# A change to a kernel

A Trainium2 kernel in raw Bass. Each change is traced through the code before it is run; then its result is given, and at the end why.

## The inputs

From the reference program:

~~~python
D_MODEL = 1024
BATCH = 1
SEQ = 256
DEPTH = 2
HEAD_DIM = 64
Q_BLOCK = 128
ROPE_THETA = 10000.0
NORM_EPS = 1e-6
A_HEADS = 8
A_KV_HEADS = 2
IDX_HEADS = 4
IDX_DIM = 64
DSA_TOPK = 256
B_HEADS = 8
B_KV_HEADS = 2
SWA_WINDOW = 128
C_HEADS = 8
C_KV_HEADS = 2
CMP_STRIDE = 16
CMP_LEN = 2 * CMP_STRIDE
CMP_HIDDEN = 128
SLC_BLOCK = 64
SLC_TOPN = 16
NSA_WINDOW = 512
D_HEADS = 8
Q_LORA = 256
KV_LORA = 128
NOPE_DIM = 64
ROPE_DIM = 32
V_DIM = 64
N_EVEN = (DEPTH + 1) // 2
N_ODD = DEPTH // 2
AB_SPLITS = (A_HEADS * HEAD_DIM, A_KV_HEADS * HEAD_DIM, A_KV_HEADS * HEAD_DIM, IDX_HEADS * IDX_DIM, IDX_DIM, IDX_HEADS, A_HEADS * HEAD_DIM, B_HEADS * HEAD_DIM, B_KV_HEADS * HEAD_DIM, B_KV_HEADS * HEAD_DIM, B_HEADS * HEAD_DIM)
AB_COLS = sum(AB_SPLITS)
AB_WIDTH = (A_HEADS + B_HEADS) * HEAD_DIM
CD_SPLITS = (C_HEADS * HEAD_DIM,) + (C_KV_HEADS * HEAD_DIM,) * 6 + (C_HEADS * 3, C_HEADS * HEAD_DIM, Q_LORA, KV_LORA, ROPE_DIM, D_HEADS * V_DIM)
DEPTH_2 = 1
N_MOD = 6
def setup_inputs(seed=0):
    out = dict(first_inputs(seed))
    for name, value in second_inputs(seed + 1).items():
        if name != "x":
            out[name + "_2"] = value
    return out
def setup_inputs(seed=0):
    import zlib
    import numpy as np
    out = dict(_drawn_inputs(seed))
    spreads = {}
    factors = {'a_qk_norm': 8.0,
     'a_kidx_norm': 3.982,
     'b_qk_norm': 8.0,
     'b_sinks': 64.0,
     'cd_norm': 4.69,
     'c_q_norm': 8.0,
     'c_k_norm': 8.0,
     'c_cmp_pe': 4.367,
     'd_q_lat_norm': 8.0,
     'd_kv_lat_norm': 7.853,
     'd_nope_norm': 8.0,
     'd_rope_norm': 8.0,
     'norm1_g_2': 40.739,
     'lambda_q1_2': 8.0,
     'lambda_k1_2': 8.0,
     'lambda_q2_2': 3.318,
     'lambda_k2_2': 8.0,
     'subln_g_2': 200.0,
     'pool_scale_2': 4.389,
     'norm2_g_2': 24.718,
     'b_router_group_2': 44.443,
     'b_router_expert_2': 48.363,
     'final_g_2': 25.505}
    for name, (base, spread) in spreads.items():
        noise = np.random.default_rng([zlib.crc32(name.encode()), seed]).standard_normal(out[name].shape)
        drawn = base * np.exp(spread * noise) if base else spread * noise
        out[name] = jnp.asarray(drawn.astype(out[name].dtype))
    for name, factor in factors.items():
        out[name] = (out[name] * factor).astype(out[name].dtype)
    return out
~~~

## The kernel

This version passes the check below. Parts that the changes do not touch are left out, as marked.

~~~python
import math
from contextlib import ExitStack
import numpy as np
import concourse.bass as bass
from concourse import mybir
P = 128
D = 1024
SEQ = 256
NT = SEQ // P
KD = D // P
HD = 64
NEG = -1.0e30
# ... lines 13 to 16 left out
NE = 32
FC = 4
CAP = 32
QUADS = NE // 4
SLOTS = 6
SLOT = 4096
# ... lines 23 to 64 left out
def build(nc, x, ab_w, ab_out_w, cd_w, cmp_w1, cmp_w2, uq_w, ukv_w, cd_out_w, ada_w, ada_b, in_w, pool_mt, pool_w,
          router_w, out_w, norm_rows, gate_w, up_w, down_w, consts, smalls, out):
# ... lines 67 to 69 left out
    with ctx:
# ... lines 71 to 91 left out
        def upto(name, n):
            return sem(name), before_stage.get(name, 0) + n
        def sem(name):
            name = stage_of.get(name, name)
            if name not in made:
                made[name] = ctx.enter_context(nc.semaphore("s_" + name))
            return made[name]
        ring = [sb(f"ring{i}", [P, SLOT]) for i in range(SLOTS)]
# ... lines 100 to 104 left out
        probs = sb("probs", [P, SLOT])
        PB = probs[:, 0:2048].rearrange("p (a n) -> p a n", a=2)
        PTB = probs[:, 2048:4096].rearrange("p (a b n) -> p a b n", a=2, b=2)
# ... lines 108 to 132 left out
        WT = sb("WT", [P, NT, NE])
        banks = ctx.enter_context(nc.psum_tensor("banks", [P, 8, 512], F32))
        bank = [banks[:, i, :] for i in range(8)]
        MK = sb("MK", [P, NT, NE])
        PM = sb("PM", [P, NT, NE])
# ... lines 138 to 243 left out
        def weights(name):
            return ring[index[name] % SLOTS]
# ... lines 246 to 248 left out
        def arrived(eng, name):
            i = index[name]
            eng.wait_ge(*upto(f"slot{i % SLOTS}", level[i]))
        def eslot(j):
            return (E0 + j) % SLOTS
# ... lines 254 to 265 left out
        def expert_weight(e, s, j):
            if isinstance(e, int) and e == 2 and j == 0:
                return lambda k: probs[:, 512 * k:512 * k + 512]
# ... lines 269 to 271 left out
            return lambda k: ring[eslot(3 * s + j)][:, n * k:n * k + n]
        def expert_landed(eng, e, s, i, j):
# ... lines 274 to 278 left out
            slot = eslot(3 * s + j)
            eng.wait_ge(*upto(f"slot{slot}", i * 16 + (loads_of[slot] + 16 - skipped)))
# ... lines 281 to 288 left out
        def gathered_weight(q, s, j):
# ... lines 290 to 294 left out
            if (e, j) == (3, 2):
                homes = [(qt_flat, 1024 + 256 * n) for n in range(4)] + [(MOD[:, 0, :], 256 * n) for n in range(4)]
                homes += [(qt_flat, 3584), (qt_flat, 3840), (mask_words, 0), (quarter_row, 0)]
                homes += [(ring[eslot(5)], 3072 + 256 * n) for n in range(4)]
# ... lines 299 to 302 left out
            if (e, j) == (3, 1):
                home = {at + i: a[:, 512 * i:512 * i + 512] for at, n, a in up3_homes for i in range(n)}
                return lambda k: home[k]
            return expert_weight(e, e % 2, j)
        def gathered_landed(eng, q, s, j):
            slot = eslot(3 * (s % 2) + j)
            if (s, j) == (2, 0):
                eng.wait_ge(*upto("ahead0", q * 16 + 16))
                return
            if not first_quad(q):
                if s == 0 and j < 2:
                    eng.wait_ge(*upto("fifth_early", 96))
                if (s, j) == (0, 0):
                    eng.wait_ge(*upto(f"slot{slot}", q * 16 + (loads_of[slot] + 16)))
                    return
                skipped = 0 if s % 2 == 1 and j == 2 else 1
                eng.wait_ge(*upto(f"slot{slot}", q * 32 + (loads_of[slot] + 16 * (s // 2 + 1 - skipped))))
# ... lines 320 to 326 left out
            eng.wait_ge(*upto(f"slot{slot}", loads_of[slot] + 16 * (e // 2 + 1)))
# ... lines 328 to 337 left out
        def _(sp):
# ... lines 339 to 344 left out
            sp.dma_start(ring[0][:, off:off + n].rearrange("p (k n) -> p k n", k=k), src).then_inc(sem("first_early"), 16)
            for i, (name, parts, _) in enumerate(chunks):
# ... lines 347 to 353 left out
                for off, n, k, src in parts:
                    dst = ring[i % SLOTS][:, off:off + n].rearrange("p (k n) -> p k n", k=k)
                    sp.dma_start(dst, src).then_inc(sem(f"slot{i % SLOTS}"), 16)
# ... lines 357 to 365 left out
            srcs = [lambda e: gate_w[bass.ds(e, 1), :, :].rearrange("e (p k) f -> p (e k) f", k=KD),
                    lambda e: up_w[bass.ds(e, 1), :, :].rearrange("e (p k) f -> p (e k) f", k=KD),
                    lambda e: down_w[bass.ds(e, 1), :, :].rearrange("e (p c) n -> p (e c) n", c=FC)]
            def load_expert(j, e):
                k = KD if j % 3 < 2 else FC
                sp.dma_start(ring[eslot(j)][:, :].rearrange("p (k n) -> p k n", k=k), srcs[j % 3](e))\
                  .then_inc(sem(f"slot{eslot(j)}"), 16)
            def load_third_gate(e):
                sp.dma_start(probs[:, :].rearrange("p (k n) -> p k n", k=KD), srcs[0](e)).then_inc(sem("ahead0"), 16)
# ... lines 375 to 381 left out
            def load_fourth_up(homes):
                for at, n, dst in homes:
                    sp.dma_start(dst.rearrange("p (k n) -> p k n", k=n), up3[:, at:at + n, :]).then_inc(sem("ahead4"), 16)
            def load_first(j):
                s, n = chunks[NFRONT - SLOTS + j][2]
                sp.wait_ge(*upto(s, n))
                load_expert(j, j // 3)
            sp.wait_ge(*upto("shift_moved", 1))
            load_third_up(0)
            load_fourth_down(1, 0, MOD[:, 0, :])
            load_fourth_down(2, 0, qt_flat[:, 3584:4096])
            load_fourth_down(2, 512, mask_words[:, :])
            load_fourth_down(2, 768, quarter_row[:, :])
            sp.wait_ge(*upto("e_rope", NT))
            load_fourth_up(up3_homes[0:2])
            load_first(2)
            load_first(0)
            sp.wait_ge(*upto("ada_s", 12))
            sp.dma_start(extra[:, :].unsqueeze(1), down2[:, 3:4, :]).then_inc(sem("ahead2"), 16)
            load_first(1)
            sp.wait_ge(*upto("pT", U0[4]))
            sp.wait_ge(*upto("pv", U0[4]))
            load_third_gate(2)
            load_fourth_down(0, 0, qt_flat[:, 1024:2048])
            sp.dma_start(Y[:, :, D:2 * D].rearrange("p t (k n) -> p t k n", k=2),
                         gate3[:, 4:8, :].rearrange("p (t k) n -> p t k n", t=2)).then_inc(sem("ahead3"), 16)
            load_first(3)
            sp.wait_ge(*upto("esub", 2))
            sp.dma_start(SMB[:, KD:KD + D].unsqueeze(1), down2[:, 2:3, :]).then_inc(sem("ahead2"), 16)
            sp.wait_ge(*upto("post", U0[4]))
            load_fourth_up(up3_homes[2:])
            load_first(4)
            load_first(5)
            sp.wait_ge(*upto("wout_y", 4))
            load_third_up(1)
            load_third_up(3)
            sp.wait_ge(*upto("moe_xn", NT))
            load_third_up(2)
            sp.wait_ge(*upto("route_mm", NT))
            sp.dma_start(hT_flat.rearrange("p (k n) -> p k n", k=4), gate3[:, 0:4, :]).then_inc(sem("ahead3"), 16)
            sp.wait_ge(*upto("x_in", 2))
            sp.dma_start(X[:, :, :], down2[:, 0:2, :]).then_inc(sem("ahead2"), 16)
            def load_pairs(slot_free):
                for j in (0, 1):
                    slot_free(j, 0)
                    load_expert(j, 4)
                for j in (2, 3, 4, 5):
                    slot_free(j, j // 3)
                    load_expert(j, 2 + j // 3)
                with sp.Fori(2, NE // 2 - 1) as i:
                    for j in (2, 3, 4, 5):
                        slot_free(j, i * 2 + (j // 3 - 2))
                        load_expert(j, i * 2 + j // 3)
                    for j in (0, 1):
                        slot_free(j, i * 2)
                        load_expert(j, i * 2 + 2)
                for j in (2, 3, 4, 5):
                    slot_free(j, NE - 4 + j // 3)
                    load_expert(j, NE - 2 + j // 3)
            def load_gathered(j, e, freed_by):
                sp.wait_ge(*upto("g_down" if j % 3 == 2 else "g_gu", freed_by + 1))
                if e % 4 == 2 and j % 3 == 0:
                    load_third_gate(e)
                else:
                    load_expert(j, e)
            def dense_free(j, e):
                if j % 3 < 2:
                    sp.wait_ge(*upto("gu_mm", e * FC + FC))
                else:
                    sp.wait_ge(*upto("down_mm", e + 1))
            sp.wait_ge(*upto("flag", 1))
            crowded = sp.value_load(crowd[0:1, 0:1], min_val=0, max_val=1)
            with sp.If(crowded == 0):
                for part in range(4):
                    sp.wait_ge(*(upto("part_placed", part + 1) if part < 3 else upto("g_gu", 1)))
                    for j in range(2):
                        dst = ring[eslot(j)][:, 1024 * part:1024 * part + 1024].rearrange("p (k n) -> p k n", k=2)
                        sp.dma_start(dst, srcs[j](4)[:, 2 * part:2 * part + 2, :])\
                          .then_inc(sem("fifth_early" if part < 3 else f"slot{eslot(j)}"), 16)
                load_gathered(2, 4, 0)
# ... lines 462 to 478 stand in the diff
                for half in range(2):
                    sp.dma_start(ring[eslot(5)][:, 2048 * half:2048 * half + 2048].rearrange("p (k n) -> p k n", k=2),
                                 down[:, 2 * half:2 * half + 2, :]).then_inc(sem(f"last_down{half}"), 16)
            with sp.Else():
                load_pairs(dense_free)
            sp.wait_ge(*upto("ahead4", FOURTH))
            sp.dma_start(MOD[:, 0, :].unsqueeze(1), norm_rows[:, 2:3]).then_inc(sem("final_const"), 16)
            for t in range(NT):
                for c in range(2):
                    sp.wait_ge(*upto("out", 2 * t + c + 1))
                    sp.dma_start(out[t * P:(t + 1) * P, 512 * c:512 * c + 512], X[:, t, 512 * c:512 * c + 512])\
                      .then_inc(sem("st"), 16)
            sp.wait_ge(*upto("st", 32 * NT))
        ROOTS = [("ab0", 60, 1), ("ab1", 61, 1), ("abi0", 0, 3), ("abi1", 32, 3), ("abk0", 3, 2), ("abk1", 35, 2),
                 ("abq0", 5, 8), ("abq1", 37, 8), ("aaq0", 13, 8), ("aaq1", 45, 8), ("cd0", 0, 1), ("cd1", 1, 1), ("cdl0", 0, 7), ("cdl1", 8, 7),
                 ("cdq0", 16, 8), ("kc", 32, 2), ("cdq1", 24, 8), ("dh0", 0, 24), ("dh1", 24, 24), ("e10", 0, 1), ("e11", 1, 1),
                 ("esub0", 0, 4), ("esub1", 4, 4), ("moe0", 0, 1), ("moe1", 1, 1),
                 ("fin0", 0, 1), ("fin1", 1, 1)]
        ROOT = {r[0]: i + 1 for i, r in enumerate(ROOTS)}
        @block.gpsimd
        def _(pool):
            pool.memset(mhalf[:, :], -0.5).then_inc(sem("half"), 1)
            pool.wait_ge(*upto("half", 1))
            for n, (name, a, k) in enumerate(ROOTS):
                r = N_CMP if name == "kc" else P
                pool.wait_ge(*upto("ms", n + 1))
                pool.tensor_tensor(rs[0:r, a:a + k], st2[0:r, a:a + k], mhalf[0:r, a:a + k], ALU.pow)\
                    .then_inc(sem("root"), 1)
                if name == "dh1":
                    for t in range(NT):
                        q3 = Dq[t].rearrange("p (h d) -> p h d", h=8)
                        k3 = Dk[:, t, :].rearrange("p (h d) -> p h d", h=8)
                        pool.wait_ge(*upto("l_norm", t + 1))
                        pool.tensor_tensor(q3, q3, small("gain_dq").unsqueeze(1).to_broadcast([P, 8, 96]), ALU.mult)\
                            .then_inc(sem("l_gain"), 1)
                        pool.tensor_tensor(k3[:, :, 0:64], k3[:, :, 0:64],
                                           small("gain_dk").unsqueeze(1).to_broadcast([P, 8, 64]), ALU.mult)\
                            .then_inc(sem("l_gain"), 1)
        @block.scalar
        def _(act):
            def sumsq(src, dst, name, scratch):
                act.activation(scratch, src, ACT.Square, accum_out=dst).then_inc(sem(name), 1)
            def turned_last(t, half):
                act.wait_ge(*upto("mx_T", 2 * t + half + 1))
                act.activation(hT[:, 4 * half:4 * half + 4, t * P:(t + 1) * P],
                               bank[half][:, :].rearrange("p (k n) -> p k n", k=4), ACT.Copy)\
                   .then_inc(sem("mx_Tv" if half else "mx_Ta"), 1)
            def last_squares(t, c):
                n = 2 * t + c
                act.wait_ge(*upto("wout_x", 2 * c + t + 1))
                if c == 1:
                    act.wait_ge(*upto("moe_ss", t + 1))
                act.activation(part((2560, 3072)[t], 512)[:, 0, :], X[:, t, 512 * c:512 * c + 512], ACT.Square, scale=1.0 / 32,
                               accum_out=st[:, n:n + 1]).then_inc(sem("moe_ss"), 1)
            def turned_rows(tag, t, col=None):
                act.wait_ge(*upto(tag + "_T", 2 * t + 1))
                ts = slice(t * P, (t + 1) * P)
                if col is None:
                    act.activation(hT[:, 0:4, ts], bank[4 + 2 * t][:, :].rearrange("p (k n) -> p k n", k=4), ACT.Copy)\
                       .then_inc(sem(tag + "_Ta"), 1)
                    return
                a = SM[col][0]
                for k in range(4):
                    ins = act.activation(hT[:, k, ts], bank[4 + 2 * t][:, k * P:(k + 1) * P], ACT.Copy,
                                         scale=SMB[:, a + k:a + k + 1])
                ins.then_inc(sem(tag + "_Ta"), 1)
            def evac_cols(tag, total, own=None):
                for c in range(-(-total // 512)):
                    n = min(512, total - 512 * c)
                    act.wait_ge(*upto(tag + "_mm", 2 * c + 1))
                    act.activation(Y[:, 0, 512 * c:512 * c + n], win_bank(c, 0)[:, 0:n], ACT.Copy)\
                       .then_inc(sem(tag + "_Pa"), 1)
                    if own is not None and c >= own:
                        act.wait_ge(*upto(tag + "_Pv", c))
                        act.wait_ge(*upto(tag + "_mm", 2 * c + 2))
                        act.activation(Y[:, 1, 512 * c:512 * c + n], win_bank(c, 1)[:, 0:n], ACT.Copy)\
                           .then_inc(sem(tag + "_Pv"), 1)
                    yield c
            def squares_of_x(name, t, at=0):
                sumsq(X[:, t, :], st[:, at + t:at + t + 1], name + "_ss", Y[:, t, D:2 * D])
# ... lines 559 to 736 left out
                if n % 4 == 3:
                    take_cd(5, n // 4, 7)
            attention(1, after=output_gate, early=turned_compressed)
            for t in range(NT):
                act.wait_ge(*upto("cdin_Pv" if t else "cdin_Pa", 6))
                act.activation(cd_columns(5, t), cd_columns(5, t), ACT.Silu).then_inc(sem("cd_z"), 1)
            for j in range(0, 8, 2):
                act.wait_ge(*upto("dq_T", j + 1))
                act.activation(QT[0:96, 2 * j:2 * j + 2, :], bank[4 + j % 4][0:96, :], ACT.Copy)\
                   .then_inc(sem("dq_Ta"), 1)
            attention(2)
            for t in range(NT):
                turned_rows("cdm", t)
            act.wait_ge(*upto("lam", 2))
            act.activation(lam[:, 2:4], lam[:, 0:2], ACT.Exp).then_inc(sem("lam_e"), 1)
            for t in range(NT):
                act.wait_ge(*upto("cdout_x", 3 + t))
                squares_of_x("e1", t)
                turned_rows("e1x", t)
            taken = evac_cols("win", 2048)
            for c in range(3):
                next(taken)
            for j in range(0, 4, 2):
                act.wait_ge(*upto("eq_T", j + 1))
                act.activation(QT[:, 2 * j:2 * j + 2, :], bank[4 + j % 4][:, :], ACT.Copy).then_inc(sem("eq_Ta"), 1)
            def heads_squared(t):
                act.wait_ge(*upto("post", U0[3] + 2 * t + 2))
                act.activation(Y[:, t, 2048:2560], Y[:, t, 0:512], ACT.Square)\
                   .then_inc(sem("esub_sq"), 1)
            e0 = U0[3]
            exp_unit(e0)
            exp_unit(e0 + 1)
            next(taken)
            evac_PT(e0)
            evac_PT(e0 + 1)
            exp_unit(e0 + 2)
            exp_unit(e0 + 3)
            evac_PT(e0 + 2)
            evac_PT(e0 + 3)
            heads_squared(0)
            turned_rows("em", 0)
            heads_squared(1)
            turned_rows("em", 1)
            last_squares(0, 0)
            last_squares(1, 0)
            last_squares(0, 1)
            turned_last(0, 0)
            turned_last(0, 1)
            last_squares(1, 1)
            turned_last(1, 0)
            turned_last(1, 1)
            act.wait_ge(*upto("g_x", 1))
            act.activation(XG[:, 0:4, :], bank[0][:, :].rearrange("p (k n) -> p k n", k=4), ACT.Copy)\
               .then_inc(sem("g_xc"), 1)
            act.wait_ge(*upto("r_n", 1))
            for t in range(NT):
                act.activation(rt[:, t, 3, 16:20], rt[:, t, 1, 0:4], ACT.Exp, bias=rt[:, t, 4, 8:9],
                               accum_out=rt[:, t, 4, 0:1]).then_inc(sem("r_e"), 1)
                act.activation(rt[:, t, 2, 0:32], rt[:, t, 0, 4:36], ACT.Exp, bias=rt[:, t, 4, 9:10]).then_inc(sem("r_e"), 1)
            def silu_gates(e, first=False):
                for c in range(FC):
                    act.wait_ge(*upto("gu_mm", e * FC + (c + 1)))
                    if c == 0 and not first:
                        act.wait_ge(*upto("hid", e * FC))
                    act.activation(sig[:, c, :], bank[c][:, 0:SEQ], ACT.Silu).then_inc(sem("hid_e"), 1)
            def take_tokens(q, half):
                act.wait_ge(*upto("g_x", 2 * q + half + 1))
                act.wait_ge(*upto("g_gu", 4 * q))
                act.activation(XG[:, 4 * half:4 * half + 4, :],
                               bank[3 * half][:, :].rearrange("p (k n) -> p k n", k=4), ACT.Copy).then_inc(sem("g_xc"), 1)
            def gathered_silu(e):
                act.wait_ge(*upto("g_gu", e + 1))
                if e > 0:
                    act.wait_ge(*upto("g_hid", e))
                act.activation(SIG, bank[1][0:64, 0:256], ACT.Silu).then_inc(sem("g_sig"), 1)
            def take_hidden(e):
                act.wait_ge(*upto("g_ht", e + 1))
                if e > 0:
                    act.wait_ge(*upto("g_down", e))
                act.activation(HG, hidden_psum(e // 4)[:, 0:128], ACT.Copy).then_inc(sem("g_hc"), 1)
# ... lines 817 to 824 stand in the diff
                            take_tokens(e // 4 + 1, half)
                for b in range(4):
                    act.wait_ge(*upto("sums", b + 1))
                    act.activation(Y[:, b // 2, D + 512 * (b % 2):D + 512 * (b % 2) + 512], bank[4 + b][:, :], ACT.Square,
                                   scale=1.0 / 32, accum_out=st[:, b:b + 1]).then_inc(sem("sum_ss"), 1)
            with act.Else():
                act.wait_ge(*upto("ahead4", FOURTH))
                silu_gates(0, True)
                with act.Fori(1, NE) as e:
                    silu_gates(e)
                for t in range(NT):
                    act.wait_ge(*upto("res", t + 1))
                    squares_of_x("fin", t)
        @block.vector
        def _(v):
            count = {}
            def go(ins, name):
                ins.then_inc(sem(name), 1)
                count[name] = count.get(name, 0) + 1
            def link(ins, name="dve"):
                go(ins, name)
                v.wait_ge(*upto(name, count[name]))
            roots = [0]
            def means(k, scale, rws=P, a=0, eps=EPS):
                go(v.tensor_scalar(st2[0:rws, a:a + k], st[0:rws, a:a + k], scale, eps, ALU.mult, ALU.add), "ms")
            def rooted():
                roots[0] += 1
                v.wait_ge(*upto("root", roots[0]))
            def root(k, scale, rws=P):
                means(k, scale, rws)
                rooted()
            def turned_rows(tag, t, col=None):
                v.wait_ge(*upto(tag + "_T", 2 * t + 2))
                dst = hT[:, 4:8, t * P:(t + 1) * P]
                src = bank[5 + 2 * t][:, :].rearrange("p (k n) -> p k n", k=4)
                if col is None:
                    go(v.tensor_copy(dst, src), tag + "_Tv")
                else:
                    a = SM[col][0]
                    go(v.tensor_tensor(dst, src, bc_dim(SMB[:, a + 4:a + 8], 4, P), ALU.mult), tag + "_Tv")
            def evac_cols(tag, total, cs_):
                for c in cs_:
                    n = min(512, total - 512 * c)
                    v.wait_ge(*upto(tag + "_mm", 2 * c + 2))
                    go(v.tensor_copy(Y[:, 1, 512 * c:512 * c + n], win_bank(c, 1)[:, 0:n]), tag + "_Pv")
            def scale_x(name, t, rows_=None):
                v.wait_ge(*upto(name + "_ss", t + 1))
                means(1, 1.0 / D, a=t)
                rooted()
                if rows_ is None:
                    go(v.tensor_scalar(Y[:, t, 0:D], X[:, t, :], rs[:, t:t + 1], None, ALU.mult), name + "_xn")
                else:
                    go(v.scalar_tensor_tensor(out=Y[:, t, 0:D], in0=Y[:, t, 0:D], scalar=rs[:, t:t + 1],
                                              in1=MOD[:, rows_[1], :], op0=ALU.mult, op1=ALU.add), name + "_xn")
            def add_x(tag, j, gate=None, scale=None):
                product = part(0, 512)[:, 0, :] if tag == "wout" else tmp[:, :]
                c, t = j // 2, j % 2
                cols = slice(512 * c, 512 * c + 512)
                v.wait_ge(*upto(tag + "_mm", j + 1))
                src = bank[j % 4][:, :]
                if gate is not None:
                    link(v.tensor_tensor(product, src, MOD[:, gate, cols], ALU.mult))
                    src = product
                link(v.tensor_tensor(X[:, t, cols], X[:, t, cols], src, ALU.add), tag + "_x")
                if scale is not None and tag == "wout":
                    rows = by_chunk(Y[:, t, 0:D]).transpose([0, 2, 1])[:, 64 * c:64 * c + 64, :]
                    link(v.tensor_tensor(rows, by_partition(X[:, t, cols]), by_partition(MOD[:, scale, cols]), ALU.mult),
                         tag + "_y")
                elif scale is not None:
                    link(v.tensor_tensor(Y[:, t, cols], X[:, t, cols], MOD[:, scale, cols], ALU.mult), tag + "_y")
            def add_and_norm(tag, name, turned, gate=None, rows_=None, col=None, beside=lambda n: None):
                scale = None if rows_ is None else rows_[0]
                for j in range(3):
                    add_x(tag, j, gate, scale)
                    beside(j)
                scale_x(name, 0, rows_)
                beside(3)
                turned_rows(turned, 0, col)
                beside(4)
                add_x(tag, 3, gate, scale)
# ... lines 905 to 1424 left out
            def place(t):
                v.wait_ge(*upto("tile_placed", t + 1))
                link(v.tensor_tensor(PM[:, t, :], PM[:, t, :], bank[2][:, NE * t:NE * t + NE], ALU.add))
# ... lines 1428 to 1430 left out
            def weights_of_experts():
# ... lines 1432 to 1437 left out
                link(v.tensor_tensor(WT[:, :, :], WT[:, :, :], inverse.to_broadcast([P, NT, NE]), ALU.mult))
# ... lines 1439 to 1451 left out
            def dense_experts():
# ... lines 1453 to 1467 left out
                with v.Fori(0, NE) as e:
# ... lines 1469 to 1472 left out
                    for j in range(4):
                        t, c = j // 2, j % 2
                        a = yacc[t][:, 512 * c:512 * c + 512]
                        v.scalar_tensor_tensor(out=a, in0=bank[4 + j][:, :], scalar=WT[:, t, bass.ds(e, 1)], in1=a,
                                               op0=ALU.mult, op1=ALU.add).then_inc(sem("acc"), 1)
                v.wait_ge(*upto("acc", 4 * NE))
# ... lines 1479 to 1511 left out
            link(v.tensor_reduce(st[:, 0:1], bank[2][:, 2 * NE:3 * NE], AX.X, ALU.max))
# ... lines 1513 to 1520 left out
            with v.If(crowded == 0):
                for e in range(NE):
                    q = e // 4
                    if e < NE - 1:
                        hidden(e)
                    if e == NE - 2:
                        hidden(NE - 1)
# ... lines 1528 to 1561 left out
        def _(pe):
# ... lines 1563 to 2070 left out
            def place_first():
                pe.wait_ge(*upto("mk", 1))
                pe.matmul(bank[2][:, 0:NE], before, MK[:, 0, :], start=True, stop=True).then_inc(sem("tile_placed"), 1)
            def count_first():
                pe.wait_ge(*upto("ones", 1))
                pe.wait_ge(*upto("g_sel", 1))
                pe.matmul(bank[2][:, NE:2 * NE], ones, MK[:, 0, :], start=True, stop=False)
                pe.matmul(bank[2][:, 2 * NE:3 * NE], ones, MK[:, 0, :], start=False, stop=False)
            def place_second():
                pe.wait_ge(*upto("mk", 2))
                pe.matmul(bank[2][:, NE:2 * NE], before, MK[:, 1, :], start=False, stop=False)
                pe.matmul(bank[2][:, 2 * NE:3 * NE], ones, MK[:, 1, :], start=False, stop=True).then_inc(sem("tile_placed"), 1)
# ... lines 2083 to 2207 left out
            with pe.Else():
# ... lines 2209 to 2226 left out
                with pe.Fori(2, NE // 2) as i:
# ... lines 2228 to 2270 left out
def kernel(**inputs):
# ... lines 2272 to 2293 left out
    arrays = {
# ... lines 2295 to 2302 left out
        "gate_w": a["w_gate_2"][0], "up_w": a["w_up_2"][0], "down_w": a["w_down_2"][0], "consts": consts,
# ... lines 2304 to 2314 left out
~~~

## The check

Each version is built for the chip and then run in the instruction-level simulator with its race detector on. The run must end, and the outputs must be finite and agree with the reference within bounds. A version can fail by a data race, a semaphore race, a deadlock, NaN or inf, wrong values, a read of memory that it has not written, or a refusal by the build. The simulator fills memory that was never written with NaN and refuses most reads of bytes that still belong to an earlier tile. The race detector takes semaphore waits and drains, with what follows from them, as order. Queue order serves between TensorE's matmuls and transposes, except in the row-tile case below; on another engine it does not order a compute instruction's write after an earlier compute instruction's read, whatever the distance. It also counts as data races, when nothing orders them, two engines on one PSUM bank and 32-partition quadrant, reads included; two matmuls from different row tiles of one tiling mode into one bank and quadrant; and two Pool instructions in which different Q7 cores both read or both write the same 16 partitions, the cores being counted from each operand's start partition. A wait on an engine's compute instruction covers its earlier compute instructions. Most reads of SBUF or PSUM bytes last written under another tensor's name are refused, padding included.

## Change 1, to the kernel above

~~~diff
--- before.py
+++ after.py
@@ -462,17 +462,13 @@
                 sp.wait_ge(*upto("g_down", 2))
                 sp.dma_start(ring[eslot(5)][:, 3072:4096].unsqueeze(1), down3[:, 3:4, :])\
                   .then_inc(sem(f"slot{eslot(5)}"), 16)
-                load_gathered(3, 5, 1)
                 load_gathered(4, 5, 1)
-                load_gathered(0, 6, 2)
                 load_gathered(5, 5, 3)
                 for e in range(6, NE - 2):
-                    for j in range(1 if e == 6 else 0, 3):
-                        once_in_four = e % 2 == 0 and j == 0
-                        load_gathered(3 * (e % 2) + j, e, e - 4 if once_in_four else e - 2)
+                    for j in (1, 2):
+                        load_gathered(3 * (e % 2) + j, e, e - 2)
                 for e in (NE - 2, NE - 1):
-                    for j in range(2):
-                        load_gathered(3 * (e % 2) + j, e, e - 4 if e % 2 == 0 and j == 0 else e - 2)
+                    load_gathered(3 * (e % 2) + 1, e, e - 2)
                 load_gathered(2, NE - 2, NE - 4)
                 sp.wait_ge(*upto("g_down", NE - 2))
                 down = srcs[2](NE - 1)
@@ -817,8 +813,19 @@
             act.wait_ge(*upto("flag", 1))
             crowded = act.value_load(crowd[0:1, 0:1], min_val=0, max_val=1)
             with act.If(crowded == 0):
+                def load_gate(e):
+                    if e == 8:
+                        act.wait_ge(*upto("fifth_early", 96))
+                    home = probs if e % 4 == 2 else ring[eslot(3 * (e % 2))]
+                    act.dma_start(home[:, :].rearrange("p (k n) -> p k n", k=KD),
+                                  gate_w[bass.ds(e, 1), :, :].rearrange("e (p k) f -> p (e k) f", k=KD))\
+                       .then_inc(sem("ahead0" if e % 4 == 2 else f"slot{eslot(3 * (e % 2))}"), 16)
                 for e in range(NE):
                     gathered_silu(e)
+                    if e % 4 != 0 and e + 2 < NE:
+                        load_gate(e + 2)
+                    if e % 4 == 2 and e + 4 < NE:
+                        load_gate(e + 4)
                     take_hidden(e)
                     if e % 4 == 3 and e // 4 + 1 < QUADS:
                         for half in range(2):
~~~

### Trace

**Step 1. Hunks.**
- SP, `crowded == 0` branch: `load_gathered(3, 5, 1)`, `load_gathered(0, 6, 2)` and every j % 3 == 0 load in the loops go. Up and down loads stay. Touched: ring[eslot(0)], ring[eslot(3)], `probs`; semaphores of those two slots and `ahead0`.
- ACT: new `load_gate(e)` issues the DMA from ACT into ring[eslot(3 * (e % 2))], or into `probs` when e % 4 == 2. It increments by 16 the slot semaphore or `ahead0`, and waits on `fifth_early` 96 only for e == 8.
- ACT loop: after `gathered_silu(e)`, `load_gate(e + 2)` if e % 4 != 0, and `load_gate(e + 4)` if e % 4 == 2.

**Step 2. Legality of the new DMA.** It is a plain copy from HBM to SBUF, destination viewed `p (k n)`, source `p (e k) f`, both [128, 8, 512], the same form as `load_expert`. The Trainium skill's DMA page allows plain DMAs from ACT through hardware descriptor generation. Partitions are dim 0 on the SBUF side and the increment is 16. `e` is a Python int, so the `% 4` choice is made at build time. Nothing is refused here.

**Step 3. Which gates SP loaded before.** Expert 4 is loaded by the four-part loop with `srcs[j](4)`, which remains. The removed calls give: gate 5 after g_gu ≥ 2 (freed_by 1), gate 6 into `probs` after g_gu ≥ 3, then for e = 6..29 gate 7 after g_gu ≥ 6, gate 8 after ≥ 5, gate 9 after ≥ 8, gate 10 after ≥ 7, and last 30 (≥ 27) and 31 (≥ 30). In this branch gate 3 was never put in a ring slot: it comes ahead of time through `gate3[:, 0:4, :]` into `hT_flat` and `gate3[:, 4:8, :]` into Y, on `ahead3`.

**Step 4. A middle trip and the last ones.** ACT e = 5: g_gu ≥ 6 has been waited for, gate 7 goes into eslot(3), last used by expert 5: free. e = 6: gate 8 into eslot(0), last used by expert 4: free at g_gu ≥ 7; gate 10 into `probs`, used by expert 6: free. e = 7: gate 9 into eslot(3). e = 26: gates 28 and 30. e = 29: gate 31. e = 30 and 31: e + 2 is not below 32, nothing. The set 7..31 is covered once each, and each load follows the product that frees its home.

**Step 5. The first trips.** e = 0: 0 % 4 == 0, nothing. e = 1: 1 % 4 != 0 and 3 < 32, so `load_gate(3)`: gate 3 into ring[eslot(3)], +16 on that slot. e = 2: `load_gate(4)` into ring[eslot(0)], +16 on that slot, then `load_gate(6)` into `probs`. e = 3: `load_gate(5)` into ring[eslot(3)]. So two loads exist that the former sequence did not have, gates 3 and 4. Does any condition in the hunk drop them? The only tests are `e % 4 != 0`, `e % 4 == 2` and the upper bounds; none excludes e = 1 or e = 2.

**Step 6. Gate 4 against SP's four parts.** SP still writes ring[eslot(0)] columns 0..4095 in parts of 1024, parts 0 to 2 incrementing `fifth_early`, part 3 the slot. These issue after `part_placed` 1..3 and g_gu ≥ 1. ACT writes all 4096 columns after g_gu ≥ 3. What orders ACT's write after the completion of SP's writes? ACT waits on `fifth_early` only if `e == 8`; here e is 4. The wait on g_gu ≥ 3 reports PE's products for experts 0 to 2. `gathered_landed` asks for `fifth_early` only under `if not first_quad(q)`, so only from expert 4 on. Neither ACT nor, in the printed lines, what g_gu 3 stands for has waited on part 3's slot increment. The skill's DMA page says two DMAs are not ordered by queue or engine, only by waiting on the completion semaphore. Two DMA writes to the same SBUF bytes therefore stand with nothing between them. The values are equal, but the accesses are still unordered.

**Step 7. PE's read of gate 4.** PE for q = 1, s = 0 waits for `fifth_early` 96 and slot ≥ q * 16 + loads_of + 16 = loads_of + 32. Expert 0 gave loads_of + 16, SP's part 3 gives +32, ACT's extra load gives +48. Threshold 32 can be met by SP's part, before ACT's whole load has landed. PE may then read eslot(0) while ACT's DMA still writes it. That is a second data race.

**Step 8. Gate 3 and gate 5.** The overwrite of eslot(3) by gate 3 follows g_gu ≥ 2, so expert 1 has been read: harmless in itself. Counts on that slot: expert 1 gives loads_of + 16, gate 3 +32, gate 5 +48, gate 7 +64. PE's wait for expert 5 (q = 1, s = 1, skipped = 1) is 32 + loads_of + 16 * (0 + 1 - 1) = loads_of + 32. Gate 3's landing meets it. Gate 5 is issued by ACT after g_gu ≥ 4, and PE can read eslot(3) while gate 5 is in flight, or see gate 3's data. For expert 7 the wait is loads_of + 48, met by gate 5. The slot stays one load behind to the end, so every odd expert from 5 has an uncovered gate read. On a late landing this gives wrong values too.

**Step 9. `ahead0`.** The first third-gate load gives 16, gate 6 gives 32, gate 10 gives 48; PE waits q * 16 + 16, which is 32 for q = 1. That agrees. `probs` is free after g_gu ≥ 3, which ACT has waited for through `gathered_silu(2)`.

**Step 10. Deadlock.** Does moving loads behind ACT's work block PE? Gate 8 is issued at ACT e = 6, needing g_gu ≥ 7, while PE needs it for g_gu 9. Gate 9 at e = 7 needs g_gu ≥ 8. Gate 6 at e = 2 needs 3. No load waits on its own consumer. Extra increments only raise counts, so `wait_ge` does not hang. The `fifth_early` wait at ACT e = 6 depends only on SP's early parts.

**Step 11. Weighing.** The earliest fault is ACT's `load_gate(4)` writing ring[eslot(0)] over SP's parts with no wait on their completion; it exists on every schedule, since no chain in the printed lines joins them. The reads of experts 4 and 5 under uncovered DMA writes follow. The ambiguous slot wait is a semaphore race met at PE's expert 5, after ACT's write has been issued. Wrong values would need a particular timing. The expected outcome is a report of a data race.

Verdict before the run: it fails with a data race (chance of passing: 4 in 100).

### Result

The version failed with a data race.

~~~text
RaceCondition: Single-core race (core 0)
WRITE(ring3) without proper synchronization with prior op WRITE(ring3) that updates s_all_early to 32, but this WRITE only waited on s_all_early >= 16. Both are SDMA packets (numbered per (queue, engine) ring, over the whole run, in the order their producers registered them): prior is packets on HWDGE queue of SP (qSPDynamicHW) engines 0,1,2,3,4,5,6,7,8,9,10,11,12,13,14,15 (#81 on engine 0); current is packets on HWDGE queue of Activation (qActDynamicHW) engines 0,1,2,3,4,5,6,7,8,9,10,11,12,13,14,15 (#1 on engine 0): different DMA queues, and nothing but a waited semaphore orders packets acros [cut]
Prior Instruction I-198 :  SP DMACopy wait:S[s_all_placed]>=3 out=[dt.float32@ring3_set:[[4096, 128], [1, 1024]]] in=[dt.float32@in_gate_w_set+2097152:[[4096, 128], [1, 1024]]] queue=qSPDynamicHW mode=Copy oob_is_err=True cce_op=AluOpType.bypass single_packet=False ant_dge_precooked=True  update:S[s_all_early]+=16
Current Instruction I-960 : ACT DMACopy out=[dt.float32@ring3_set:[[4096, 128], [1, 4096]]] in=[dt.float32@in_gate_w_set+2097152:[[4096, 128], [1, 4096]]] queue=qActDynamicHW mode=Copy oob_is_err=True cce_op=AluOpType.bypass single_packet=False ant_dge_precooked=True  update:S[s_slot3]+=16
~~~

## Trying a fix

Steps 5 and 6 found this fault: I-960 is ACT's `load_gate(4)` into ring3, `eslot(0)`; I-198 is SP's first gate-4 part, whose rise of `s_all_early` to 32 is unwaited. Step 8's surplus gate 3 is the same slip; both loads need dropping.

~~~diff
--- before.py
+++ after.py
@@ -823,5 +823,5 @@
                 for e in range(NE):
                     gathered_silu(e)
-                    if e % 4 != 0 and e + 2 < NE:
+                    if e % 4 != 0 and 4 < e + 2 < NE:
                         load_gate(e + 2)
                     if e % 4 == 2 and e + 4 < NE:
~~~

The bound removes only gates 3 and 4 from ACT, so gates 5 to 31 are loaded once each. The counts agree again: gate 5 and SP's last part of gate 4 each bring their slot to `loads_of` + 32, and gate 7 brings `eslot(3)` to + 48. Gate 5 now follows g_gu 4 instead of 2, which cannot block expert 5. The remaining risk is an unprinted dependence of the Activation queue, which seems small. Chance of passing: 90 in 100.

The patched version passed the check.

The passing run confirms that dropping ACT's loads of gates 3 and 4 clears the check; the patched version was not run on a chip. The patch cures the fault: the duplicate writes are gone and no wait was added. It gives up no needed load, since `hT_flat` and Y hold gate 3 and SP fetches gate 4. The run does not test the `e == 8` wait on `fifth_early` alone.

## Why change 1 failed

The deciding rule is in the message and on the Trainium skill's DMA page: only a waited completion semaphore orders the DMAs of two queues. Before the change, SP loaded gate 4 once. The next write of `eslot(0)`, gate 8, followed g_gu ≥ 5, and PE waits for `fifth_early` 96 before it reads expert 4.

The reported pair writes equal bytes, so it alone would leave right data. A chip could still be harmed by the surplus slot counts: the surplus gate 3 can meet PE's wait for expert 5 (`loads_of` + 32), and the surplus gate 4 its wait for expert 8 (`loads_of` + 48), before those experts' own gates land. That consequence was not run.

The trace in hindsight. The trace's forecast of a data race was right. Steps 5 and 6 decided it: the first trips showed `load_gate(4)` at e = 2, and the lone `e == 8` wait left SP's parts uncovered. Step 6 leaned on left-out PE lines for what g_gu 3 stands for; the result settles that doubt, since ACT's known count stopped short of SP's first part. The faults of steps 7 and 8 were not reported. The patched version lacks both, because each slot again receives only the loads that PE's waits count.

To carry over. When prefetches move to another engine's loop, list by hand which items the first trips load: loading again an item that another queue already loads can be an unordered write, unless a wait covers the first load's completion, and its extra increment can meet a later wait on that slot too early, unless the waits count it.
